# A change to a kernel

A Trainium2 kernel in Tile. Each change is traced through the code before it is run; then its result is given, and at the end why.

## The inputs

From the reference program:

~~~python
D_MODEL = 1024
BATCH = 1
SEQ = 256
DEPTH = 2
N_A_LAYERS = (DEPTH + 1) // 2
N_C_LAYERS = DEPTH // 2
D_FF = 4 * D_MODEL
EPS = 1e-6
NEG = -1e30
CONV_WIDTH = D_MODEL // 2
CONV_GROUPS = 8
CONV_K = 3
MLA_HEADS = 8
MLA_NOPE = 64
MLA_ROPE = 32
MLA_V = 64
MLA_KV_RANK = 256
MLA_Q_RANK = 3 * MLA_KV_RANK
ROPE_THETA = 10000.0
MLA_Q_BLOCK = 128
A_IN = 3 * CONV_WIDTH + MLA_Q_RANK + MLA_KV_RANK + MLA_ROPE
A_MIX = CONV_WIDTH + MLA_HEADS * MLA_V
NSA_HEADS = 16
NSA_GROUPS = 4
NSA_REP = NSA_HEADS // NSA_GROUPS
NSA_DH = 64
CMP_LEN = 32
CMP_STRIDE = 16
SLC_LEN = 64
N_SEL = 16
WINDOW = 512
NSA_Q_BLOCK = 32
FORCE_BONUS = 1e4
KV_W = NSA_GROUPS * NSA_DH
C_MIX = NSA_HEADS * NSA_DH
C_IN = C_MIX + 6 * KV_W + 3 * NSA_HEADS
CHUNK = 64
N_META = 16
PAD_FRONT = 128 - N_META
Q_BLOCK = 128
NORM_EPS = 1e-6
NEG_INF = -1e30
A_HEADS = 8
A_DIM = 64
IDX_HEADS = 8
IDX_DIM = 64
IDX_SCALE = (IDX_DIM ** -0.5) * (IDX_HEADS ** -0.5)
TOPK_MAX = 256
B_HEADS = 4
B_DK = 64
B_DV = 128
def setup_inputs(seed=0):
    out = dict(first_inputs(seed))
    for name, value in second_inputs(seed + 1).items():
        if name != "x":
            out[name + "_2"] = value
    return out
def setup_inputs(seed=0):
    import zlib
    import numpy as np
    out = dict(_drawn_inputs(seed))
    spreads = {}
    factors = {'a_q_norm': 6.515,
     'a_kv_norm': 4.178,
     'c_cmp_pe_k': 8.0,
     'rel_bias_2': 8.0,
     'norm_g_2': 3.895,
     'final_g_2': 2.878,
     'gla_gate_b_2': 5.421}
    for name, (base, spread) in spreads.items():
        noise = np.random.default_rng([zlib.crc32(name.encode()), seed]).standard_normal(out[name].shape)
        drawn = base * np.exp(spread * noise) if base else spread * noise
        out[name] = __import__('jax').numpy.asarray(drawn.astype(out[name].dtype))
    for name, factor in factors.items():
        out[name] = (out[name] * factor).astype(out[name].dtype)
    return out
~~~

## The kernel

This version passes the check below. Parts that the changes do not touch are left out, as marked.

~~~python
import math
from contextlib import ExitStack, nullcontext
import numpy as np
import concourse.bacc as _bacc
import concourse.bass as bass
import concourse.tile as _tile
from concourse import mybir
F32 = mybir.dt.float32
F32R = mybir.dt.float32r
AF = mybir.ActivationFunctionType
OP = mybir.AluOpType
AX = mybir.AxisListType
PSUM = bass.MemoryType.PSUM
D = 1024
SEQ = 256
# ... lines 16 to 19 left out
AHEAD, RAWS, PARTS = 4, 3, 8
# ... lines 21 to 36 left out
def _const_a():
    f = np.float32
    half = 16
    inv = np.power(f(10000.0), -np.arange(half, dtype=f) / f(half)).astype(f)
# ... lines 41 to 61 left out
def _const_c():
# ... lines 63 to 71 left out
    for p, hs in enumerate(_nsa_heads()):
        for gg, h in enumerate(hs):
# ... lines 74 to 118 left out
def _const_cd():
    f = np.float32
    inv = np.power(f(10000.0), -np.arange(32, dtype=f) / f(32)).astype(f)
# ... lines 122 to 142 left out
def _prep_2(o, meta, rel_bias, norm_g, final_g, w_ab, w2, gb, w_out_ab, w_cd, w_out_cd):
    o["metaT"] = np.ascontiguousarray(meta.T.reshape(8, 128, META).transpose(1, 0, 2)).reshape(128, 8 * META)
    aq, ak, av, ag, iq, ik, iw, bq, bk, bv, bg, ba = np.split(
# ... lines 146 to 150 left out
    rb = np.zeros((128, 8), np.float32)
    rb[:32] = rel_bias
    g2 = np.zeros((128, 256), np.float32)
    g2[96:112] = w2
    o["ab_s"] = np.concatenate([rb, g2, _cols(gb), _cols(norm_g[0]), _cols(norm_g[1])], 1)
    o["cab"] = _const_ab()
    cq, ck, cv, cg, dq, dk, dv, dg = np.split(w_cd, np.cumsum([256, 256, 512, 512, 512, 512, 512]).tolist(), 1)
    o["cd_in"] = _tiles(np.concatenate([dk, dq, dv, dg, ck, cq, cv, cg], 1))
    o["cd_out"] = _pairs(w_out_cd)
    o["fg"] = np.ascontiguousarray(np.broadcast_to(final_g, (128, D)))
    o["ccd"], o["cdec"] = _const_cd()
def prep(x, norm_mix_pre, norm_mix_post, norm_mlp_pre, norm_mlp_post, mlp_w1, mlp_w2, a_w_in,
# ... lines 163 to 168 left out
    o["ca"] = _const_a()
    gains = []
    for l in range(2):
        for g in (norm_mix_pre, norm_mix_post, norm_mlp_pre, norm_mlp_post):
            gains.append(_cols(g[l]))
    gains.append(_cols(a_q_norm[0]))
    gains.append(_cols(a_kv_norm[0]))
    for i in range(3):
        gains.append(_cols(a_conv_w[0, i]))
    o["gains"] = np.concatenate(gains, 1)
    w = a_w_in[0]
    wg_b, wg_c, whv, wcq, wckv, wkr = np.split(w, np.cumsum([512, 512, 512, 768, 256]).tolist(), 1)
# ... lines 181 to 211 left out
        a, b = at[1].start, at[1].stop
        h = a // self.w
        return self.tiles[h][:, a - self.w * h:b - self.w * h]
class Stream:
    def __init__(self, tc, raw, hi, lo, blocks):
        self.tc, self.nc, self.pools = tc, tc.nc, (raw, hi, lo)
        self.counts, self.halves = [], []
        for ap, w in blocks:
            n = -(-w // 1024)
# ... lines 221 to 231 stand in the diff
            self.nc.sync.dma_start(raw[:, p], ap[:, p])
            if between:
                between(i)
        with ExitStack() as c:
            for i in self.after:
                c.enter_context(self.tc.issue_after(i))
            self.count += 1
            e = self.nc.gpsimd if self.share and self.count % self.share == 0 else self.nc.vector
            for p in pieces:
                self.last = self.nc.scalar.activation(hi[:, p], raw[:, p], AF.Copy).ins
                e.tensor_tensor(lo[:, p], raw[:, p], hi[:, p].bitcast(F32), op=OP.subtract)
        self.ready.append((hi, lo))
# ... lines 244 to 248 left out
    def take(self, ahead=None):
# ... lines 250 to 252 left out
        self.fill(AHEAD if ahead is None else ahead)
        return Block([h for h, _ in b]), Block([l for _, l in b])
T_SEQ = ((0, 128), (128, 256))
T_ALL = ((0, 128), (128, 256), (144, 272))
HALVES = slice(0, 64), slice(64, 128)
class K:
    def __init__(self, ctx, tc, i, out, stop=None, dump=None):
        self.tc, self.nc, self.i, self.out, self.stop, self.dump = tc, tc.nc, i, out, stop, dump or {}
        pool = lambda n, b, **k: ctx.enter_context(tc.tile_pool(name=n, bufs=b, **k))
# ... lines 262 to 264 left out
        self.np_ = pool("norm", 2)
        self.raw, self.hi, self.lo = pool("raw", RAWS), pool("hi", PARTS), pool("lo", PARTS)
        self.dram = pool("dram", 1, space=bass.MemoryType.DRAM)
        self.pools = {"d": pool("pd", 2, space=PSUM), "m": pool("pm", 2, space=PSUM), "w": pool("pw", 4, space=PSUM)}
    def psum(self, which):
        return self.pools[which].tile([128, 512], F32, tag="p" + which, name="p" + which)
# ... lines 271 to 279 left out
    def hilo(self, hi, lo, src):
        self.nc.scalar.activation(hi, src, AF.Copy)
        self.nc.vector.tensor_tensor(lo, src, hi.bitcast(F32), op=OP.subtract)
    def start(self):
        nc, cp, i = self.nc, self.cp, self.i
        self.mhalf = cp.tile([128, 8], F32, name="mhalf")
        nc.vector.memset(self.mhalf, -0.5)
        self.gains = cp.tile([128, i["gains"].shape[1]], F32, name="gains")
        x = self.xt(SEQ, "x0")
# ... lines 289 to 292 left out
        with self.tc.tile_pool(name="warm", bufs=1) as wp:
# ... lines 294 to 309 left out
        return t[:, :8 * n].rearrange("p (k n) -> p k n", k=8)
    def xt(self, n, name):
        t = self.xp.tile([128, 8 * T2], F32, tag="x", name=name)
        return t[:, :8 * n].rearrange("p (k n) -> p k n", k=8)
    def row(self, n, tag="r", **k):
        return self.np_.tile([128, T2], F32, tag=tag, name=tag, **k)[:, :n]
    def pair(self, n, tag, **k):
        t = self.np_.tile([128, 2 * T2], F32, tag=tag, name=tag, **{"bufs": 3, **k})
        return t[:, :2 * n].rearrange("p (k n) -> p k n", k=2)
# ... lines 319 to 325 stand in the diff
    def columns(self, ps, sq, tiles, first, last):
        for k in range(sq.shape[1]):
            for j, (a, b) in enumerate(tiles):
                self.mm(ps[:, j:j + 1], sq[:, k, a:b], self.mean, first and k == 0 and j == 0,
                        last and k == sq.shape[1] - 1)
    def rows(self, row, rc, tiles):
        for j, (a, b) in enumerate(tiles):
            self.mm(row[:, a:b], rc[:, j:j + 1].broadcast_to([128, 128]), self.ident)
    def rstd(self, srcs, scale):
        ps = self.psum("m")
        for i, s in enumerate(srcs):
            self.columns(ps[:, 508:510], s, T_SEQ, i == 0, i == len(srcs) - 1)
        rc = self.power(ps[:, 508:510], scale)
        self.rows(ps, rc, T_SEQ)
        return ps[:, :SEQ]
    def square(self, x, n):
        d = self.pair(n, "sq", bufs=4)
        self.nc.scalar.activation(d, x, AF.Square)
        return d
    def total(self, sqs):
        for s in sqs[1:]:
            self.nc.gpsimd.tensor_tensor(sqs[0], sqs[0], s, op=OP.add)
        self.nc.gpsimd.tensor_tensor(sqs[0][:, 0], sqs[0][:, 0], sqs[0][:, 1], op=OP.add)
        return sqs[0][:, :1]
    def split(self, x, g, xh, xl):
        hi = self.nc.scalar.activation(xh, x, AF.Copy, scale=g).ins
        self.nc.vector.scalar_tensor_tensor(xl, x, g, xh.bitcast(F32), op0=OP.mult, op1=OP.subtract)
        return hi
    def enter(self, x, g, n):
        xh, xl = self.xg("xh", F32R, n), self.xg("xl", F32R, n)
        self.sqs, self.tiles = [], (T_SEQ if n == SEQ else T_ALL, None)
        for k in range(8):
            self.split(x[:, k], g[:, k:k + 1], xh[:, k], xl[:, k])
# ... lines 359 to 362 left out
        with self.tc.issue_after(last):
            self.sqs = [self.square(x[:, k:k + 2], n) for k in range(0, 8, 2)]
        return xh, xl
    def lead(self, two, third, hx, lx, n, outer=True):
        tiles, meta = self.tiles
        off = n - tiles[-1][1]
        ps = self.psum("m")
        sums = ps[:, 508:508 + len(tiles)]
        rc = None
        def stats(k):
            nonlocal rc
            if k == 6:
                self.columns(sums, self.total(self.sqs), tiles, True, True)
                with self.tc.high_priority():
                    rc = self.power(sums, 1.0)
        self.proj(*two, hx, lx, outer=outer, hook=stats)
        r = self.row(n)
        def rows(k):
            if k == LEADK:
                with self.tc.high_priority():
                    self.rows(ps[:, off:], rc, tiles)
                    if meta is not None:
                        self.mm(ps[:, :META], meta.broadcast_to([META, 128]), self.ident[:META, :META])
                    self.nc.scalar.activation(r, ps[:, :n], AF.Copy)
        third(rows)
        return rc, r
    def done(self, i, n, acc):
        nc = self.nc
        g, name = self.post
        if i == 0:
            self.sqs, self.sums = [], self.psum("m")
            if name:
                self.xn = self.xt(SEQ, name)
        if i % 2 == 0:
            self.sq = self.pair(SEQ, "sq", bufs=4)
        s = self.sq[:, i % 2:i % 2 + 1]
        self.last = nc.scalar.activation(s[:, 0], acc, AF.Square).ins
        self.sqs.append(s)
        add = lambda e, a, b: e.tensor_tensor(self.sqs[a], self.sqs[a], self.sqs[b], op=OP.add)
# ... lines 402 to 408 left out
        else:
            nc.scalar.activation(self.xn[:, n], acc, AF.Copy, scale=g[:, n:n + 1])
    def cross(self, x, g2, xh, xl, meta=None):
        nc, xn = self.nc, self.xn
        ps = self.sums
        self.scratch = self.psum("d")
        self.columns(ps[:, 508:510], self.sqs[6], T_SEQ, True, False)
        self.busy(BUSY[0])
        self.columns(ps[:, 508:510], self.sqs[4], T_SEQ, False, False)
        self.columns(ps[:, 508:510], self.sqs[7], T_SEQ, False, True)
        rc = self.power(ps[:, 508:510], 1.0)
        self.st.after = [self.first, self.last]
        self.st.fill(len(self.st.ready) + GAPFILL)
        self.busy(BUSY[1])
        self.rows(ps, rc, T_SEQ)
        self.busy(BUSY[2])
        row = ps[:, :SEQ]
        self.sqs, self.tiles = [], (T_SEQ, meta)
        prev = None
        def after(f, *args, **kw):
            nonlocal prev
            with self.tc.issue_after(prev) if prev is not None else nullcontext():
# ... lines 431 to 436 left out
        for k in range(8):
# ... lines 438 to 441 left out
            last = nc.scalar.activation(xh[:, k], xn[:, k], AF.Copy, scale=g2[:, k:k + 1]).ins
            after(nc.vector.scalar_tensor_tensor, xl[:, k], xn[:, k], g2[:, k:k + 1], xh[:, k].bitcast(F32),
                  op0=OP.mult, op1=OP.subtract)
            if k % 2:
                self.sqs.append(self.square(xn[:, k - 1:k + 1], SEQ))
        self.st.after = [prev, last]
# ... lines 448 to 454 left out
    def meta(self, g):
        nc = self.nc
        x4 = self.xt(T2, "x4")
# ... lines 458 to 461 left out
        t = self.pair(SEQ, "sq", bufs=4)[:, :, :8 * META].rearrange("p a (k n) -> p a k n", k=8)
        nc.vector.tensor_tensor(t[:, 0], x, g[:, :, None].broadcast_to([128, 8, META]), op=OP.mult)
        nc.scalar.activation(h, t[:, 0], AF.Copy)
        nc.vector.tensor_tensor(xl[:, :, :META], t[:, 0], h.bitcast(F32), op=OP.subtract)
        nc.scalar.activation(t[:, 1], x, AF.Square)
        ps = self.psum("m")[:META, :1]
        self.columns(ps, t[:, 1], ((0, META),), True, True)
        return x4, xh, xl, self.power(ps, 1.0)
    def banks(self):
        return [self.psum("w").rearrange("p (t n) -> p t n", t=2) for _ in range(4)]
    def acc_block(self, acc, w, ah, al, first, last):
        hi, lo = w
        for i, n in enumerate((0, 2, 4, 6, 1, 3, 5, 7) if last else range(8)):
            for k in range(2):
                s = slice((k * 8 + n) * 128, (k * 8 + n) * 128 + 128)
                self.mm3(acc[n // 2][:, n % 2], hi[:, s], lo[:, s], ah[k], al[k], first and k == 0 and n % 2 == 0,
# ... lines 478 to 485 left out
    def proj(self, outs, ws, xh, xl, kt=8, hook=None, outer=False, order=None):
        tiles = [(m, o, st, *w) for ot, w in zip(outs, ws) for m, (o, st) in enumerate(ot)]
        ks = order or range(kt)
        for k, t in [(k, t) for k in ks for t in tiles] if outer else [(k, t) for t in tiles for k in ks]:
            m, o, st, hi, lo = t
            s = slice((m * kt + k) * 128, (m * kt + k) * 128 + 128)
            self.mm3(o, hi[:, s], lo[:, s], xh(k), xl(k), st and k == ks[0], k == ks[-1])
            if hook and t is tiles[-1 if outer else 0]:
                hook(k)
    def take2(self, n, xh, xl, kt=8):
        ws = [self.st.take() for _ in range(n)]
        zs = [self.psum("d").rearrange("p (t n) -> p t n", t=2) for _ in range(n)]
        self.proj([[(z[:, 0], True), (z[:, 1], False)] for z in zs], ws,
                  lambda k: xh[:, k], lambda k: xl[:, k], kt)
        return zs
    def tiles2(self, n, xh, xl, s=slice(0, T2), banks="dd"):
        ws = [self.st.take() for _ in range(n)]
        ps = [[self.psum(b)[:, :s.stop - s.start] for b in banks[2 * i:2 * i + 2]] for i in range(n)]
        self.proj([[(p, True) for p in pp] for pp in ps], ws, lambda k: xh[:, k, s], lambda k: xl[:, k, s])
        return [p for pp in ps for p in pp]
    def mlp(self, xh, xl, before=None):
        nc = self.nc
        with self.tc.tile_pool(name="mlp", bufs=2) as mp:
            hs, res = {}, None
            def hidden(j, z, rb):
                a = mp.tile([128, 2, SEQ], F32, tag="a", name="a")
                nc.vector.scalar_tensor_tensor(a, z, 0.0, rb, op0=OP.max, op1=OP.mult)
                h = mp.tile([128, 2, SEQ], F32, tag="h", name="h")
                nc.scalar.activation(h, a, AF.Square)
                hh = mp.tile([128, 2, SEQ], F32R, tag="hh", name="hh", bufs=4)
                hl = mp.tile([128, 2, SEQ], F32R, tag="hl", name="hl", bufs=4)
                self.hilo(hh, hl, h)
                hs[j] = (hh, hl)
            zs, r = self.lead2(xh, xl)
            rb = r[:, None, :].broadcast_to([128, 2, SEQ])
            for j in range(4):
                hidden(j, zs[j], rb)
            acc = self.banks()
            for j in range(16):
                if 4 <= j + 1 < 16:
                    hidden(j + 1, self.take2(1, xh, xl)[0], rb)
# ... lines 527 to 531 left out
    def lead2(self, xh, xl, outer=True):
        zs = [self.psum(b).rearrange("p (t n) -> p t n", t=2) for b in "ddww"]
        outs = [[(z[:, 0], True), (z[:, 1], False)] for z in zs]
# ... lines 535 to 539 left out
        rc, r = self.lead((outs[:2], ws), rest, hx, lx, SEQ, outer)
        self.rc = rc
        return zs, r
    @staticmethod
    def mlp_blocks(w1, w2):
        b = [(w1[j], 2048) for j in range(4)]
        for j in range(16):
            if 4 <= j + 1 < 16:
                b.append((w1[j + 1], 2048))
            b.append((w2[j], 2048))
        return b
    def blocks_a(self):
        f = self.full
        a, q = f("a_in"), f("a_q")
        return a[:4] + f("a_kr") + a[4:6] + [(self.i["a_kv"], 2048)] + [
            b for p in range(3) for b in (q[p], a[6 + p])] + [a[9], q[3]] + f("a_out")
    def layer_a(self, xh, xl):
        nc, tc = self.nc, self.tc
        G = self.gains
# ... lines 559 to 585 stand in the diff
            kr = lp.tile([128, SEQ], F32, name="kr")
            nc.vector.tensor_tensor(kr, z, r, op=OP.mult)
            z2 = self.psum("w")[:, :SEQ]
            self.mm(z2, perm, kr)
            k1 = l2.tile([128, SEQ], F32, tag="gc", name="k1")
            nc.vector.tensor_tensor(k1, z2, ksin, op=OP.mult)
            nc.vector.tensor_tensor(kr, kr, kcos, op=OP.mult)
            nc.vector.tensor_tensor(kr, kr, k1, op=OP.add)
            held = {}
            def conv_tile(t, z):
# ... lines 596 to 600 left out
                elif kind == 1:
# ... lines 602 to 607 left out
                    nc.scalar.activation(y, u[:, 0:SEQ], AF.Copy, scale=cw[:, i:i + 1])
# ... lines 609 to 613 left out
                else:
                    y = held["y"]
                    nc.vector.tensor_tensor(y, y, z, op=OP.mult)
                    self.hilo(mh[:, i], ml[:, i], y)
# ... lines 618 to 622 left out
            conv(1)
            kt = lp.tile([128, 8, SEQ], F32, name="kt")
            qt = lp.tile([128, 8, SEQ], F32, name="qt")
            vt = lp.tile([128, 2, 512], F32, name="vt")
            hi, lo = self.st.take()
            for b in range(2):
                z = self.psum("d").rearrange("p (t n) -> p t n", t=2)
                for j in range(2):
                    m = 2 * b + j
# ... lines 632 to 639 stand in the diff
                z = self.psum("d")
                ts = slice(t * 128, t * 128 + 128)
# ... lines 642 to 648 stand in the diff
                    nc.vector.tensor_tensor(qt[:, 2 * p + e], z[:, e], tq[e], op=OP.mult)
                if p == 3:
                    acc = self.banks()
                self.mla_pair(p, qt, kt, vt, mask, mh, ml, l3, "d" if p == 3 else "w")
                if p < 3:
                    conv(2 + p)
# ... lines 655 to 660 stand in the diff
        pts = []
        for e in range(2):
            h = 2 * p + e
            s = self.psum(bank)
            self.mm(s[:, 0:128], qt[:, h, 0:128], kt[:, h, 0:128], True, False)
            self.mm(s[:, 128:384], qt[:, h, 128:256], kt[:, h], False, True)
            sm = l3.tile([128, 384], F32, tag="sm", name="sm")
            st = l3.tile([128, 4], F32, tag="st", name="st")
            for q, (a, b) in enumerate(((0, 128), (128, 384))):
                nc.vector.tensor_tensor_reduce(sm[:, a:b], s[:, a:b], mask[:, a:b], scale=1.0, scalar=3e38,
                                               op0=OP.add, op1=OP.min, accum_out=st[:, q:q + 1])
                nc.scalar.activation(sm[:, a:b], sm[:, a:b], AF.Exp, scale=-1.0, bias=st[:, q:q + 1],
                                     accum_out=st[:, 2 + q:3 + q])
            nc.vector.reciprocal(st[:, 2:4], st[:, 2:4])
            for q, (a, b) in enumerate(((0, 128), (128, 384))):
# ... lines 676 to 682 left out
            else:
                nc.scalar.activation(ps, pt[:, :384], AF.Copy)
            pts.append(ps)
        o = self.psum("m")
        for e in range(2):
            c = (2 * p + e) * 64
            self.mm(o[64 * e:64 * e + 64, 0:256], vt[:, 0, c:c + 64], pts[e][:, 0:256], True, False)
        for e in range(2):
            c = (2 * p + e) * 64
            self.mm(o[64 * e:64 * e + 64, 128:256], vt[:, 1, c:c + 64], pts[e][:, 256:384], False, True)
        self.hilo(mh[:, 4 + p], ml[:, 4 + p], o[:, :256])
# ... lines 694 to 697 left out
    def layer_c(self, xh, xl):
        nc, tc = self.nc, self.tc
        with tc.tile_pool(name="lc", bufs=1) as lp, tc.tile_pool(name="lc2", bufs=2) as l2:
            tile = lambda shape, name: lp.tile(shape, F32, name=name)
            w1 = [l2.tile([128, 1024], F32, tag="q2", name=f"w1{a}", bufs=3) for a in range(2)]
# ... lines 703 to 707 left out
            qt = self.xt(SEQ, "qt")
            kh = lp.tile([128, 2, 2, 512], F32R, name="kh")
            kl = lp.tile([128, 2, 512], F32R, name="kl")
            vt, gt, rq = tile([128, 2, 512], "vt"), tile([128, 2, 3, 16], "gt"), tile([128, SEQ], "rq")
            kbd, vbd = tile([128, 2, 32], "kbd"), tile([128, 2, 2, 64], "vbd")
            pct = tile([128, 2, 2, 128], "pct")
            zs, r = self.lead2(xh, xl)
            rc, rb = self.rc, r[:, None, :].broadcast_to([128, 2, SEQ])
            nc.vector.tensor_scalar(rq, r, -0.125, None, op0=OP.mult)
            blk = self.nsa_blocks(zs[:2], rb, cw, lp)
            for gp in range(2):
                k = l2.tile([128, 512], F32, tag="pm1", name="kcat", bufs=3)
                kcat = k.rearrange("p (kt b n) -> p kt b n", kt=2, b=2)
                for b in range(2):
                    nc.vector.tensor_tensor(kcat[:, :, b], zs[2 + b][:, gp].rearrange("p (kt n) -> p kt n", kt=2),
                                            r.rearrange("p (kt n) -> p kt n", kt=2), op=OP.mult)
                for gg, h in enumerate(HALVES):
                    nc.scalar.activation(kh[h, gp, gg], k[h], AF.Copy)
                    nc.vector.tensor_tensor(kl[h, gp], k[h], kh[h, gp, gg].bitcast(F32), op=OP.subtract)
                    nc.scalar.activation(kh[HALVES[1 - gg], gp, gg], k[h], AF.Copy)
            q2, pts = {}, {}
            def queries(j):
                q = qt[:, 2 * j:2 * j + 2]
                nc.vector.tensor_tensor(q, self.take2(1, xh, xl)[0], rq[:, None, :].broadcast_to([128, 2, SEQ]), op=OP.mult)
                q2[j] = l2.tile([128, 2, 2, SEQ], F32R, tag="q2", name="q2", bufs=3)
                for gg, h in enumerate(HALVES):
                    nc.scalar.activation(q2[j][h, gg], q[h], AF.Copy)
                    nc.vector.tensor_tensor(q2[j][HALVES[1 - gg], gg], q[h], q2[j][h, gg].bitcast(F32),
                                            op=OP.subtract)
            def values():
                zv = [self.psum("d"), self.psum("d")]
                for hf in range(2):
                    hi, lo = self.st.take()
                    for k in range(4):
                        s = slice(512 * k, 512 * k + 512)
                        for t in range(2):
                            ts = slice(128 * t, 128 * t + 128)
                            kk = 4 * hf + k
                            self.mm3(zv[t], xh[:, kk, ts], xl[:, kk, ts], hi[:, s], lo[:, s], kk == 0, kk == 7)
                for t in range(2):
                    nc.scalar.activation(vt[:, t], zv[t], AF.Copy, scale=rc[:, t:t + 1])
            def scores(p, bank="w"):
                pts[p] = self.nsa_scores(p, q2[p // 2][:, :, p % 2], kh, kl, gt, l2, bank)
            out = lambda p: self.nsa_out(p, pts.pop(p), vt, vbd, pct, mh, ml)
            cmp = lambda ps, gp: self.nsa_cmp(ps, gp, qt, kbd, cs, gt, pct, l2)
            queries(0)
            self.nsa_gates(xh, xl, r, cs[:, 512:514], gt, lp)
            scores(0)
            self.nsa_compress(self.psum("d"), blk, w1, cw, cs[:, 514:516], kbd, vbd, lp)
            mh = lp.tile([128, 8, SEQ], F32R, tag="mh", name="mh")
            ml = lp.tile([128, 8, SEQ], F32R, tag="ml", name="ml")
# ... lines 759 to 777 left out
    def nsa_gates(self, xh, xl, r, has, gt, lp):
# ... lines 779 to 781 left out
        ge = lp.tile([48, SEQ], F32, name="ge")
        nc.vector.tensor_tensor(ge, z[0:48], r[0:48], op=OP.mult)
        nc.scalar.activation(ge, ge, AF.Exp, scale=-1.0)
# ... lines 785 to 792 left out
    def nsa_blocks(self, zs, rb, cw, lp):
        nc = self.nc
        blk = []
        for a, z in enumerate(zs):
            t = lp.tile([128, 2048], F32, tag="mh" if a == 0 else "ml", name=f"zz{a}")
# ... lines 798 to 800 left out
            for gg, s in enumerate(HALVES):
                nc.vector.tensor_tensor(zg[0:64, :, gg, :], z[s], rb[s], op=OP.mult)
            nc.scalar.activation(zz[64:128, :, 0:255], zz[0:64, :, 1:256], AF.Copy)
            zv = zz.rearrange("p g (n s) -> p s g n", s=16)
            pe = cw[:, 16 * a:16 * a + 16]
            for hf in range(2):
                for g in range(4):
                    nc.gpsimd.tensor_tensor(
                        b[:, 8 * hf:8 * hf + 8, g], zv[:, 0:16:2, g, hf:hf + 15],
                        pe[:, 8 * hf:8 * hf + 8, None].broadcast_to([128, 8, 15]), op=OP.add)
            blk.append(b)
        return blk
    def nsa_compress(self, ps, blk, w1, cw, half, kbd, vbd, lp):
# ... lines 814 to 819 left out
        u = lp.tile([128, 60], F32, name="u")
        e = lp.tile([128, 60], F32, name="e")
        hd = lp.tile([128, 4, 16], F32, name="hd")
# ... lines 823 to 828 left out
        nc.scalar.activation(e, e, AF.Tanh, scale=math.sqrt(2.0 / math.pi))
# ... lines 830 to 837 left out
        for gg, s in enumerate(HALVES):
            nc.vector.tensor_copy(kbd[s, :, 16 * gg:16 * gg + 16], kp[s].rearrange("p (gp n) -> p gp n", gp=2))
        hr = lp.tile([128, 2, 4, 32], F32, name="hr")
        nc.vector.tensor_copy(
            hr[64:128], hg[64:128].rearrange("p gp gg n -> p gp (gg n)")[:, :, None, :].broadcast_to([64, 2, 4, 32]))
# ... lines 843 to 847 left out
    def nsa_cmp(self, ps, gp, qt, kbd, cs, gt, pct, l2):
# ... lines 849 to 854 left out
        sm = l2.tile([128, 16, 16], F32, tag="scm", name="scm", bufs=1)
        sf = sm.rearrange("p a b -> p (a b)")
        st = l2.tile([128, 2, 16], F32, tag="st1", name="st1")
        nc.vector.tensor_tensor(sf, s, cs[:, 256 * gp:256 * gp + 256], op=OP.add)
        nc.vector.tensor_reduce(st[:, 0], sm, axis=AX.X, op=OP.min)
        nc.vector.tensor_tensor(sm, sm, st[:, 0, :, None].broadcast_to([128, 16, 16]), op=OP.subtract)
        nc.scalar.activation(sf, sf, AF.Exp, scale=-1.0)
# ... lines 862 to 865 left out
        nc.vector.tensor_tensor(sm, sm, st[:, 1, :, None].broadcast_to([128, 16, 16]), op=OP.mult)
# ... lines 867 to 870 left out
    def nsa_scores(self, p, q2, kh, kl, gt, l2, bank):
# ... lines 872 to 876 left out
        for gg in range(2):
            st = l2.tile([128, 2, 2, 2], F32, tag=f"st{gg}", name=f"st{gg}")
            h = HALVES[gg]
            pm = []
            for t in range(2):
# ... lines 882 to 885 left out
                s = s.rearrange("p (kt b n) -> p b kt n", b=2, n=128)
                pt = l2.tile([128, 2, t + 1, 128], F32, tag=f"pm{t}", name=f"pm{t}", bufs=3)
                pm.append(pt)
                bias = (cb[:, gg, 0:128] if t == 0 else cb[:, gg, 128:384]).rearrange("p (kt n) -> p kt n", n=128)
                for b in range(2):
                    o = pt[:, b]
                    nc.vector.tensor_tensor_reduce(o, s[:, b], bias, scale=1.0, scalar=3e38, op0=OP.add, op1=OP.min,
                                                   accum_out=st[:, 0, t, b:b + 1])
                    nc.scalar.activation(o, o, AF.Exp, scale=-1.0, bias=st[:, 0, t, b:b + 1],
# ... lines 895 to 902 left out
            for b in range(2):
                tp = self.psum("m")
                for j, src in enumerate((pm[0][:, b, 0], pm[1][:, b, 0], pm[1][:, b, 1])):
# ... lines 906 to 909 left out
                else:
                    nc.scalar.activation(d, tp[:, :384], AF.Copy)
                pts[gg, b] = d
        return pts
    def nsa_out(self, p, pts, vt, vbd, pct, mh, ml):
# ... lines 915 to 918 left out
        for b in range(2):
            for kt in range(2):
                for gg in range(2):
                    c = 256 * b + 64 * (2 * gp + gg)
                    qs = slice(0, 256) if kt == 0 else slice(128, 256)
                    src = pts[gg, b][:, 0:256] if kt == 0 else pts[gg, b][:, 256:384]
                    self.mm(o[64 * gg:64 * gg + 64, qs], vt[:, kt, c:c + 64], src, False, b == 1 and kt == 1)
        self.hilo(mh[:, p], ml[:, p], o)
    def by_token(self, dst, tiles):
        nc = self.nc
        n = len(tiles)
        for t, (a, b) in enumerate(((0, 16), (16, 144), (144, 272))):
# ... lines 931 to 949 left out
        ps = self.psum("w")[0:8, :400]
# ... lines 951 to 961 left out
    def layer_ab(self, xh, xl, x, g):
        nc, tc = self.nc, self.tc
        with tc.tile_pool(name="ab", bufs=1) as lp, tc.tile_pool(name="ab2", bufs=2) as l2:
# ... lines 965 to 1000 left out
                kdj = l2.tile([128, T2], F32, tag="rl", name="kd")
# ... lines 1002 to 1017 left out
            with tc.tile_pool(name="dsa", bufs=2) as dp:
# ... lines 1019 to 1061 left out
    def decays(self, nz, eb, en, ed, gp):
# ... lines 1063 to 1066 left out
        one = tile([128, 1], "one")
# ... lines 1068 to 1081 left out
        nc.scalar.activation(eb, bc, AF.Exp, scale=1.0 / 16)
        nc.scalar.activation(en, bc, AF.Exp, scale=-1.0 / 16)
# ... lines 1084 to 1091 left out
        nc.scalar.activation(ed, ed, AF.Exp, scale=1.0 / 16)
        nc.scalar.activation(dec, dec, AF.Exp, scale=1.0 / 16)
        return dec
    def select(self, nz, ps, r, mk, iq, gp, l2):
# ... lines 1096 to 1107 left out
        for t, sc in enumerate(mk):
            wd = sc.shape[1]
            for h in range(8):
# ... lines 1111 to 1113 left out
                rl = l2.tile([128, T2], F32, tag="rl", name="rl")[:, :wd]
# ... lines 1115 to 1128 left out
        st = gp.tile([128, 4, 128], F32, tag="gst", name="gst", bufs=1)
# ... lines 1130 to 1207 left out
        nc.scalar.activation(sm, sm, AF.Exp, scale=-1.0)
# ... lines 1209 to 1217 left out
    def dsa_scores(self, pr, aq, ak, skew, mk, dp, bank):
# ... lines 1219 to 1221 left out
        for g in range(2):
# ... lines 1223 to 1226 left out
            st = dp.tile([128, 4], F32, tag="st", name="st", bufs=4)
            bs = []
            for t, wd in ((0, 144), (1, 272)):
# ... lines 1230 to 1232 left out
                bs.append(b)
                nc.gpsimd.tensor_tensor(b, tt[:, T2 - wd:], mk[t], op=OP.add)
                nc.vector.tensor_tensor_reduce(b, s, b, scale=1.0, scalar=3e38, op0=OP.add, op1=OP.min,
                                               accum_out=st[:, t:t + 1])
                nc.scalar.activation(b, b, AF.Exp, scale=-1.0, bias=st[:, t:t + 1], accum_out=st[:, 2 + t:3 + t])
            nc.vector.reciprocal(st[:, 2:4], st[:, 2:4])
            for t, b in enumerate(bs):
                rc = st[:, 2 + t:3 + t]
                nc.vector.tensor_scalar(pmeta[:, t, g], b[:, 0:16], rc, None, op0=OP.mult)
                nc.vector.tensor_scalar(b[:, 16:], b[:, 16:], rc, None, op0=OP.mult)
            p = self.psum("m")
            for j, src in enumerate((bs[0][:, 16:144], bs[1][:, 16:144], bs[1][:, 144:272])):
# ... lines 1245 to 1248 left out
            else:
                nc.scalar.activation(pt, p[:, :384], AF.Copy)
            pts.append(pt)
# ... lines 1252 to 1255 left out
        nc.scalar.activation(pmt, p[0:32, :256], AF.Copy)
# ... lines 1257 to 1271 left out
    def layer_cd(self, xh, xl, x):
# ... lines 1273 to 1275 left out
        with tc.tile_pool(name="cd", bufs=1) as lp, tc.tile_pool(name="cd2", bufs=2) as l2, \
                tc.tile_pool(name="cd4", bufs=4) as l4:
            tile = lambda shape, name: lp.tile(shape, F32, name=name)
# ... lines 1279 to 1286 left out
            mkb, idb = lp.tile([128, 128], BF, name="mkb"), lp.tile([128, 128], BF, name="idb")
# ... lines 1288 to 1308 left out
            for j in range(4):
                f = l2.tile([128, T2], F32, tag=f"vf{j % 2}", name=f"dk{j}")
                nc.vector.tensor_tensor(f, ps[j], r, op=OP.mult)
                dk.append(f)
# ... lines 1313 to 1315 left out
            for j in range(4):
# ... lines 1317 to 1323 left out
                else:
                    nc.scalar.activation(dkr[:, j], p, AF.Copy)
            for b in range(2):
                for j, p in enumerate(self.tiles2(1, xh, xl, S) if b else pdq):
                    nc.vector.tensor_tensor(dq[:, 2 * b + j], p, rk[:, S], op=OP.mult)
            xtok = self.xp.tile([128, 8 * T2], F32, tag="x", name="xtok")[:, :2 * D].rearrange("p (t d) -> p t d", t=2)
            for t in range(2):
                for hf in range(2):
# ... lines 1332 to 1335 left out
                    nc.scalar.activation(xtok[:, t, 512 * hf:512 * hf + 512], p, AF.Copy)
            mix = self.xt(SEQ, "mix2")
            dvt = self.values(xh, xl, r, l2, l2, "dvt")
            for t in range(2):
                p = self.psum("w")
                self.mm(p, anti, dvt[:, 1 + t])
                nc.scalar.activation(dvr[:, t], p, AF.Copy)
# ... lines 1343 to 1348 left out
            def silu(dst):
                for j, p in enumerate(self.tiles2(1, xh, xl, S)):
# ... lines 1351 to 1356 left out
            for dst, rr, s in ((ck, rk, slice(0, T2)), (cq, r, S)):
                for j, q in enumerate(self.tiles2(1, xh, xl, s)):
                    n = s.stop - s.start
                    z = l2.tile([128, T2], F32, tag="sz", name="rz")[:, :n]
                    nc.vector.tensor_tensor(z, q, rr[:, s], op=OP.mult)
# ... lines 1362 to 1390 left out
            for k in range(8):
                self.hilo(mh[:, k], ml[:, k], mix[:, k])
            self.finish(xtok, mh, ml, fg, tile)
    def stick_head(self, h, dq, dkr, idb, mkb, es, zero, wts, l2, l4):
# ... lines 1395 to 1400 left out
        for t, n in ((0, 144), (1, 272)):
# ... lines 1402 to 1406 left out
            nc.scalar.activation(om, z, AF.Sigmoid, scale=-1.0)
            nc.scalar.activation(b, z, AF.Sigmoid)
            e = es[(2 * h + t) % 4]
            nc.vector.tensor_tensor_scan(e[:, 1:n], om[:, 0:n - 1], zero.broadcast_to([128, n - 1]), initial=1.0,
# ... lines 1411 to 1413 left out
            ws.append(b)
        p = self.psum("m")
        for j, src in enumerate((ws[0][:, 0:128], ws[1][:, 128:256], ws[1][:, 0:128])):
# ... lines 1417 to 1420 left out
        else:
            nc.scalar.activation(w, p[:, :384], AF.Copy)
# ... lines 1423 to 1440 left out
    def retention(self, h, ck, cq, cvt, dect, mix, rp):
# ... lines 1442 to 1462 left out
        st = rp.tile([128, 4], F32, tag="rst", name="rst")
        jk = rp.tile([128, 128], F32, tag="rjk", name="rjk")
        for t in range(2):
            nc.scalar.activation(ob[:, t], o[:, 128 * t:128 * t + 128], AF.Copy, accum_out=st[:, t:t + 1])
# ... lines 1467 to 1470 left out
        rs = self.power(st[:, 2:4], 1.0 / 128)
# ... lines 1472 to 1477 left out
    def finish(self, xt, mh, ml, fg, tile):
# ... lines 1479 to 1481 left out
        for b in range(4):
            hi, lo = self.st.take()
            for t in range(2):
                ts = slice(128 * t, 128 * t + 128)
                for p, c, d in zip(acc[t], cuts[t], cuts[t][1:]):
                    for k in range(2):
                        s = slice(k * D + c, k * D + d)
                        kk = 2 * b + k
                        self.mm3(p, mh[:, kk, ts], ml[:, kk, ts], hi[:, s], lo[:, s], kk == 0, kk == 7)
        st = tile([128, 2, 4], "fst")
        junk = self.pair(SEQ, "sq", bufs=4).rearrange("p k n -> p (k n)")
        rs = []
        for t in range(2):
            n = len(cuts[t]) - 1
            for i, (c, d) in enumerate(zip(cuts[t], cuts[t][1:])):
                y, p = xt[:, t, c:d], acc[t][i]
                add = nc.vector.tensor_tensor(y, y, p, op=OP.add).ins
                sq = nc.scalar.activation(junk[:, :d - c], y, AF.Square, accum_out=st[:, t, i:i + 1]).ins
            with self.tc.issue_after(add):
# ... lines 1501 to 1507 stand in the diff
            with self.tc.issue_after(ts) if t else nullcontext():
                e.tensor_tensor(xt[:, t, h:h + 512], xt[:, t, h:h + 512], fg[:, h:h + 512], op=OP.mult)
        for t in range(2):
            o = self.out[128 * t:128 * t + 128]
            h = 512 * t
            z, y = xt[:, t, h:h + 512], xt[:, t, 512 - h:1024 - h]
            with self.tc.issue_after(ts if t else add), self.tc.issue_after(sq):
                nc.vector.scalar_tensor_tensor(y, y, rs[t], fg[:, 512 - h:1024 - h], op0=OP.mult, op1=OP.mult)
                nc.scalar.activation(z, z, AF.Copy, scale=rs[t])
            nc.sync.dma_start(o[:, 512 - h:1024 - h], y)
            nc.scalar.dma_start(o[:, h:h + 512], z)
    def full(self, name):
        a = self.i[name]
        return [(a[b], a.shape[2]) for b in range(a.shape[0])]
    def run(self):
        nc, i = self.nc, self.i
        blocks = self.blocks_a() + self.mlp_blocks(i["w1_0"], i["w2_0"]) + self.blocks_c() + self.mlp_blocks(
# ... lines 1525 to 1531 stand in the diff
        for j in range(4):
            self.post = (gain(4 * (j // 2) + 1 + 2 * (j % 2)), f"x{j + 1}" if j < 3 else None)
            if j == 0:
                self.layer_a(xh, xl)
            elif j == 1:
                self.mlp(xh, xl)
            elif j == 2:
                self.st.share = SHARE
                self.layer_c(xh, xl)
                self.st.share = 0
# ... lines 1542 to 1555 left out
    def second(self, x, xh, xl):
        with self.tc.tile_pool(name="ag", bufs=1) as self.agp:
# ... lines 1558 to 1572 left out
~~~

## The check

Each version is built for the chip and then run in the instruction-level simulator with its race detector on. The run must end, and the outputs must be finite and agree with the reference within bounds. A version can fail by a data race, a semaphore race, a deadlock, NaN or inf, wrong values, a read of memory that it has not written, or a refusal by the build. The simulator fills memory that was never written with NaN and refuses most reads of bytes that still belong to an earlier tile. Tile gives a tile its slot at its first write; tiles of one tag take their slots in the order in which the code first writes them, while other ready work may be reordered; a deadlock over slots is found when the kernel is built. The race detector takes semaphore waits and drains, with what follows from them, as order. Queue order serves between TensorE's matmuls and transposes, except in the row-tile case below; on another engine it does not order a compute instruction's write after an earlier compute instruction's read, whatever the distance. It also counts as data races, when nothing orders them, two engines on one PSUM bank and 32-partition quadrant, reads included; two matmuls from different row tiles of one tiling mode into one bank and quadrant; and two Pool instructions in which different Q7 cores both read or both write the same 16 partitions, the cores being counted from each operand's start partition. A wait on an engine's compute instruction covers its earlier compute instructions. Most reads of SBUF or PSUM bytes last written under another tensor's name are refused, padding included.

## Change 1, to the kernel above

~~~diff
--- before.py
+++ after.py
@@ -221,11 +221,13 @@
             self.counts.append(n)
             self.halves += [(ap[:, w // n * h:w // n * (h + 1)], w // n) for h in range(n)]
         self.ready, self.after = [], []
-        self.count, self.share = 0, 0
+        self.count, self.share, self.extra = 0, 0, None
     def _emit(self, cuts=None, between=None):
         ap, w = self.halves.pop(0)
-        tile = lambda n, dt: self.pools[n].tile([128, 1024], dt, tag=f"st{n}", name=f"st{n}")[:, :w]
-        raw, hi, lo = tile(0, F32), tile(1, F32R), tile(2, F32R)
+        tile = lambda pool, n, dt: pool.tile([128, 1024], dt, tag=f"st{n}", name=f"st{n}")[:, :w]
+        one = self.extra is not None and self.count % (RAWS + 1) == RAWS
+        raw = tile(self.extra if one else self.pools[0], 0, F32)
+        hi, lo = tile(self.pools[1], 1, F32R), tile(self.pools[2], 2, F32R)
         cuts = cuts or (0, w)
         pieces = [slice(a, b) for a, b in zip(cuts, cuts[1:])]
         for i, p in enumerate(pieces):
@@ -319,7 +321,7 @@
     def power(self, ms, scale):
         nc = self.nc
         p, n = ms.shape
-        r = self.np_.tile([128, 8], F32, tag="rc", name="rc", bufs=4)[:p, :n]
+        r = self.np_.tile([128, 8], F32, tag="rc", name="rc", bufs=6)[:p, :n]
         self.first = nc.vector.tensor_scalar(r, ms, scale, EPS, op0=OP.mult, op1=OP.add).ins
         nc.gpsimd.tensor_tensor(r, r, self.mhalf[:p, :n], op=OP.pow)
         return r
@@ -559,27 +561,40 @@
         g_q, g_kv, cw = G[:, 64:70], G[:, 70:72], G[:, 72:84]
         with tc.tile_pool(name="la", bufs=1) as lp, tc.tile_pool(name="la2", bufs=2) as l2, \
                 tc.tile_pool(name="la3", bufs=3) as l3:
+            self.st.extra = lp
             ca = lp.tile([128, 4 * SEQ + 384 + 128], F32, name="ca")
             tq = [ca[:, 0:256], ca[:, 256:512]]
             kcos, ksin, mask, perm = ca[:, 512:768], ca[:, 768:1024], ca[:, 1024:1408], ca[:, 1408:1536]
-            cr = self.xt(SEQ, "cr")
             mh = lp.tile([128, 8, SEQ], F32R, name="mh")
             ml = lp.tile([128, 8, SEQ], F32R, name="ml")
             nh = lp.tile([128, 8, SEQ], F32R, name="nh")
             nl = lp.tile([128, 8, SEQ], F32R, name="nl")
             zs, r = self.lead2(xh, xl, outer=False)
             nc.sync.dma_start(ca, self.i["ca"])
-            rb = r[:, None, :].broadcast_to([128, 2, SEQ])
-            for j in range(4):
-                nc.vector.tensor_tensor(cr[:, 2 * j:2 * j + 2], zs[j], rb, op=OP.mult)
-            def latent(s, e, g, div):
-                rr = self.rstd([self.square(cr[:, k:k + 2], SEQ) for k in range(s, e, 2)], 1024.0 / div)
-                for k in range(s, e):
-                    nc.vector.scalar_tensor_tensor(cr[:, k], cr[:, k], g[:, k - s:k - s + 1], rr,
-                                                   op0=OP.mult, op1=OP.mult)
-                    self.hilo(nh[:, k], nl[:, k], cr[:, k])
-            latent(0, 2, g_kv, 256)
-            latent(2, 8, g_q, 768)
+            rc2 = self.np_.tile([128, 8], F32, name="rc2", bufs=1)[:, :2]
+            nc.gpsimd.tensor_tensor(rc2, self.rc, self.rc, op=OP.mult)
+            sqs = []
+            for k in range(8):
+                z = zs[k // 2][:, k % 2]
+                g = g_kv[:, k:k + 1] if k < 2 else g_q[:, k - 2:k - 1]
+                self.split(z, g, nh[:, k], nl[:, k])
+                if k % 2:
+                    sqs.append(self.square(zs[k // 2], SEQ))
+            def latent(sqs, scale):
+                ps = self.psum("m")
+                self.columns(ps[:, 508:510], self.total(sqs), T_SEQ, True, True)
+                ms = self.np_.tile([128, 8], F32, tag="ms", name="ms", bufs=2)[:, :2]
+                nc.vector.scalar_tensor_tensor(ms, ps[:, 508:510], scale, rc2, op0=OP.mult, op1=OP.mult)
+                rl = self.power(ms, 1.0)
+                nc.gpsimd.tensor_tensor(rl, rl, self.rc, op=OP.mult)
+                self.rows(ps, rl, T_SEQ)
+                return rl, ps[:, :SEQ]
+            rc_kv, r_kv = latent(sqs[:1], 1024.0 / 256)
+            rr = lp.tile([128, SEQ], F32, name="rr")
+            nc.scalar.activation(rr, r_kv, AF.Copy)
+            r_q = latent(sqs[1:], 1024.0 / 768)[1]
+            for t in tq:
+                nc.vector.tensor_tensor(t, t, r_q, op=OP.mult)
             w = self.st.take()
             z = self.psum("d")[:, :SEQ]
             self.proj([[(z, True)]], [w], lambda k: xh[:, k], lambda k: xl[:, k])
@@ -632,8 +647,9 @@
                     for k in range(2):
                         s = slice((2 * m + k) * 128, (2 * m + k) * 128 + 128)
                         self.mm3(z[:, j], hi[:, s], lo[:, s], nh[:, k], nl[:, k], k == 0 and j == 0, k == 1)
-                nc.vector.tensor_copy(kt[0:64, 4 * b:4 * b + 4:2], z[0:64])
-                nc.scalar.activation(kt[64:128, 4 * b + 1:4 * b + 4:2], z[64:128], AF.Copy)
+                for e, h in enumerate(HALVES):
+                    nc.vector.tensor_tensor(kt[h, 4 * b + e:4 * b + 4:2], z[h], rr[h, None, :].broadcast_to([64, 2, SEQ]),
+                                            op=OP.mult)
             nc.scalar.activation(kt[64:128, 0::2], kr[64:128, None, :].broadcast_to([64, 4, SEQ]), AF.Copy)
             nc.vector.tensor_copy(kt[0:64, 1::2], kr[0:64, None, :].broadcast_to([64, 4, SEQ]))
             for t in range(2):
@@ -642,7 +658,7 @@
                 for k in range(2):
                     s = slice(1024 + k * 512, 1024 + k * 512 + 512)
                     self.mm3(z, nh[:, k, ts], nl[:, k, ts], hi[:, s], lo[:, s], k == 0, k == 1)
-                nc.scalar.activation(vt[:, t], z, AF.Copy)
+                nc.scalar.activation(vt[:, t], z, AF.Copy, scale=rc_kv[:, t:t + 1])
             for p in range(4):
                 z = self.take2(1, nh[:, 2:8], nl[:, 2:8], 6)[0]
                 for e in range(2):
@@ -655,6 +671,7 @@
                 if p == 2:
                     conv(5)
             self.show("mixh", mh.bitcast(F32))
+            self.st.extra = None
             self.out_proj(mh, ml, acc)
     def mla_pair(self, p, qt, kt, vt, mask, mh, ml, l3, bank):
         nc = self.nc
@@ -1501,7 +1518,7 @@
                 nc.vector.tensor_scalar(st[:, t, 3:4], st[:, t, 0:1], st[:, t, 1:2], D * EPS, op0=OP.add, op1=OP.add)
                 if n == 3:
                     ts = nc.vector.tensor_tensor(st[:, t, 3:4], st[:, t, 3:4], st[:, t, 2:3], op=OP.add).ins
-            r = self.np_.tile([128, 8], F32, tag="rc", name="rc", bufs=4)[:, :1]
+            r = self.np_.tile([128, 8], F32, tag="rc", name="rc", bufs=6)[:, :1]
             nc.gpsimd.tensor_tensor(r, st[:, t, 3:4], self.mhalf[:, :1], op=OP.pow)
             rs.append(r)
             e, h = (nc.gpsimd, 0) if t == 0 else (nc.vector, 512)
@@ -1525,7 +1542,7 @@
             i["w1_1"], i["w2_1"]) + self.blocks_ab() + self.blocks_cd()
         self.st = Stream(self.tc, self.raw, self.hi, self.lo, blocks)
         x = self.start()
-        nc.scalar.activation(self.np_.tile([128, 8], F32, tag="rc", name="rc", bufs=4), self.mhalf, AF.Exp)
+        nc.scalar.activation(self.np_.tile([128, 8], F32, tag="rc", name="rc", bufs=6), self.mhalf, AF.Exp)
         gain = lambda j: self.gains[:, 8 * j:8 * j + 8]
         xh, xl = self.enter(x, gain(0), SEQ)
         g_ab = self.ab_s[:, 266:274]
~~~

### Trace

**Step 1. The diff, hunk by hunk.**
- Stream: `extra` starts as None. Emissions with `count % 4 == 3` take their raw tile from `extra` (tag `st0`, [128,1024] F32) while it is set.
- `power`, the tail statistic and the warm-up activation: tag `rc` goes from 4 to 6 slots in all three printed places.
- layer_a: `extra = lp`. `cr` (tag `x`) and `rb` go. Splits and squares now read `zs` in PSUM. New small tiles are `rc2`, `ms` and `rr`. The `latent` statistics use one bank of pool `m` each, and `tq` inside `ca` is scaled in place.
- `kt` is now written by two vector multiplies with `rr`.
- `vt` gains `scale=rc_kv[:, t:t+1]`.
- `extra` returns to None before `out_proj`.

**Step 2. Raw tiles from `lp`.** `self.count` is read before `self.count += 1`, so it is constant while the tiles are chosen. While `extra` is set, a count with `count % 4 == 3` uses `lp`, and the three counts after it use the raw pool. Tag `st0` in `lp` has one slot. Its readers are the scalar copy into `hi` and the subtract into `lo`, both emitted in the same `_emit`. Each further tile in `lp` therefore waits only on work already emitted four counts before, which is no cycle. The raw tile is not kept: `self.ready.append((hi, lo))` holds only the split tiles. Can an emission reach `lp` after the pool closes? `self.st.extra = None` stands inside the `with` and before `out_proj`, so that call's fills return to `self.pools[0]`. The DMA, the activation and the subtract all cover `[:, :w]`, so no unwritten column is read.

**Step 3. Arithmetic of the latents.** The old code formed c = z·r and then c·g·(mean(c²)+EPS)^-0.5. The new operand is z·g, split into `nh` and `nl`. For k=0 and 1 the gain is `g_kv[:, k:k+1]`. For k=2 it is `g_q[:, 0:1]`, and for k=7 `g_q[:, 5:6]`, the same indices as `k - s` gave. The mean is `ps · 1024/div · rc2` with rc2 = rc², which is mean(c²). `power(ms, 1.0)` adds EPS and takes the -0.5 power, and the result times `self.rc` is the whole missing factor. Nothing is applied twice, and EPS stays on the normalised scale.

**Step 4. Layout of `rc`.** Is `self.rc` per token, as `rc2` needs? `columns` uses `sq[:, k, a:b]` as the stationary operand against the mean column, so token a+i lands on partition i of column j. Both `self.rc` and `ps[:, 508:510]` are [128,2] in that form with T_SEQ. `lead2` sets `self.rc = rc` before returning, so the bytes are written by then. `self.rows` turns `rl` into 256 token columns on all 128 partitions, starting from columns 0:128 and 128:256.

**Step 5. Squares and totals.** `sqs` gets four tiles, at k=1, 3, 5 and 7, from tag `sq` with four slots. The four of `enter` were last read through `self.total(self.sqs)` at k == 6 of the lead, so all can be released. `sqs[:1]` covers channels 0 and 1; `total` runs no loop there and adds its two halves. `sqs[1:]` adds three tiles into the second, covering channels 2 to 7. The two calls share no tile. `columns` receives one [128,1,256] block, so its k runs once. The Pool adds work in SBUF with equal start partitions, so each Q7 core stays on its own 16 partitions. The same holds for `rc2` and `rl`.

**Step 6. Operand legality.** `split` on VectorE reads z from PSUM and `xh` from SBUF, with g as a pointer scalar. `ms` reads one PSUM tensor and `rc2` in SBUF. The `tq` multiply reads SBUF and PSUM, and `kt` reads PSUM z and SBUF `rr`. None has two PSUM tensors, which the Trainium skill's PSUM page says would read the second as zeros. All outputs are 4-byte and in SBUF. No Pool operand is in PSUM: the Pool reads only `sqs`, `rc`, `rc2` and `rl`.

**Step 7. PSUM slots and banks.** The lead holds one `m` bank until its copy to `r`. The kv `latent` takes the other; `rr` copies it out. The q `latent` takes the first one again, and its row is read by the two `tq` multiplies, after which the slot is free for `mla_pair`'s `o`. No later `m` tile is needed to finish an earlier one. `zs` sit in d, d, w and w. The next `psum("d")` waits for the splits and square of zs[0], which need only the gains and SBUF slots. ScalarE and VectorE both read those banks; the kernel has no critical section here, so accesses by two engines to one bank are serialised by dependencies. `rows` clears written bits in the bank that holds the sums, but its write follows the read into `ms`.

**Step 8. Slots for rc.** `self.rc`, `rl` for kv and `rl` for q are live; `rc_kv` stays until `vt`. Six slots cover these and those behind. `ms` has two slots for two calls. `rc2` has one for one call, since layer_a runs only at j == 0. Its last readers are the two `ms` instructions.

**Step 9. `tq` and `ca`.** `ca` is loaded by DMA before `for t in tq`. The slices are columns 0:256 and 256:512, disjoint from `kcos`, `ksin`, `mask` and `perm`, so the keys and the mask keep their values. Every query is `z[:, e] * tq[e]`, and each `tq` is scaled once, before the pair loop. The query factor is right for all four p.

**Step 10. Keys and values.** For b=0, e=0 writes heads 0 and 2 on partitions 0:64, and e=1 writes heads 1 and 3 on 64:128. For b=1 the slices are 4:8:2 and 5:8:2. These are the old destinations, two heads each, matching z[h] as [64,2,256]. The rotary halves filled from `kr` are untouched and need no latent scale. For `vt`, partition i of tile t is token 128t+i, so `rc_kv[:, t:t+1]` is the right scalar.

**Step 11. Removed names and space.** The printed readers of `cr` and `rb` are gone; the conv lines are partly left out. One fewer `x` allocation removes a wait and adds none. `lp` grows by 4096 bytes for `st0` and 1024 for `rr`; the norm pool grows by about 160 bytes or its padding. Several pool sizes are left out, so the total cannot be formed, and this remains the open risk.

**Step 12. Weighing.** No data fault follows from the printed lines. The riskiest new access is the late read of `rc_kv` together with raw tiles inside `lp`. The six `rc` slots close the first, and `self.st.extra = None` before `out_proj` closes the second. The forecast is a pass, with lack of SBUF space as the main remaining doubt.

Verdict before the run: it passes the check (chance of passing: 84 in 100).

### Result

The version passed the check.

## Why change 1 passed

A near version read memory that it had not written, or went out of bounds:

~~~text
RuntimeError: Attempt to read data for sbuf tensor ca_187 (id: 31) accessed memory that's uninitialized
~~~

From that version to this one:

~~~diff
--- before.py
+++ after.py
@@ -571,4 +571,5 @@
             nl = lp.tile([128, 8, SEQ], F32R, name="nl")
             zs, r = self.lead2(xh, xl, outer=False)
+            nc.sync.dma_start(ca, self.i["ca"])
             rc2 = self.np_.tile([128, 8], F32, name="rc2", bufs=1)[:, :2]
             nc.gpsimd.tensor_tensor(rc2, self.rc, self.rc, op=OP.mult)
~~~

The place easiest to break is `ca`. The change adds its earliest reader in code order, `nc.vector.tensor_tensor(t, t, r_q, op=OP.mult)` for `t in tq`, which both reads and overwrites columns 0:256 and 256:512. The rewrite also replaces everything just after the load.

`ca` is a fresh tile from `lp`, 4·256+384+128 = 1536 columns. Its only printed writer that does not first read it is `nc.sync.dma_start(ca, self.i["ca"])`, which stands after `lead2`. Tile tracks the tile's accesses, so the in-place multiplies wait for this load, and later reads of `tq` wait for the multiplies.

The near version lacks only that line. Its message names an uninitialised read of `ca_187`. The message does not name the instruction; the first multiply over `tq` is likely, with `ksin`, `kcos`, `mask` and `perm` equally unloaded. The rule that decides is in the check: most reads of memory never written are refused.

The algebra holds as well. `nh` and `nl` carry z·g, and the missing factor reaches queries through `tq`, keys through `rr` and values through `scale=rc_kv[:, t:t+1]`, once each. The mean is rebuilt by multiplying with `rc2`. These follow from the code; the near run shows only the load.

On a chip. No chip run of this version is shown, and a pass in the simulator leaves that open.

The trace in hindsight. The forecast was right. Step 9 decided it: "`ca` is loaded by DMA before `for t in tq`", though it did not quote the load, and step 12 ranked `rc_kv` and the raw tiles as riskiest.

Step 5, "adds three tiles into the second", is false: for `sqs[1:]` the loop in `total` adds two tiles into it. Step 6, "the Pool reads only `sqs`, `rc`, `rc2` and `rl`", is false: `power` on the Pool also reads `self.mhalf`, and `rc2` is written there but read by VectorE in `ms`.

Step 2 did not count which emissions fall while `extra` is set; the emissions before layer_a are left out. The growth of 4096, 1024 and 160 bytes recounts correctly, and the pass settles the doubt about space.

To carry over. When a rewrite adds an early in-place use of a constant tile and replaces the code around its load, check that the DMA into that tile still stands before the first read.
